# A change to a kernel

A Trainium2 kernel in raw Bass. Each change is traced through the code before it is run; then its result is given, and at the end why.

## The inputs

From the reference program:

~~~python
D_MODEL = 1024
BATCH = 1
SEQ = 256
DEPTH = 2
GRID_W = 64
CTX_LEN = 256
N_MIXERS = 4
Q_BLOCK = 128
ROPE_BASE = 10000.0
EPS = 1e-6
ADA_CHUNKS = 6
RET_HEADS = 4
RET_DK = D_MODEL // RET_HEADS
RET_DV = 2 * RET_DK
RET_CHUNK = 128
DIFF_HEADS = 8
DIFF_DH = D_MODEL // (2 * DIFF_HEADS)
DIFF_DV = 2 * DIFF_DH
NA_HEADS = 16
NA_DH = D_MODEL // NA_HEADS
NA_WIN_H = 8
NA_WIN_W = 16
MLA_HEADS = 16
MLA_Q_RANK = 256
MLA_KV_RANK = 128
MLA_NOPE = 64
MLA_ROPE = 32
MLA_V = 64
MLA_QK = MLA_NOPE + MLA_ROPE
FFN_HIDDEN = -(-8 * D_MODEL // (3 * 256)) * 256
N_MIXERS_2 = 2
D_FF = 4 * D_MODEL
CONV_WIDTH = 31
CONV_DIM = D_MODEL
MLSTM_INNER = 2 * D_MODEL
MLSTM_HEADS = 4
MLSTM_HEAD_DIM = MLSTM_INNER // MLSTM_HEADS
QKV_CONV_WIDTH = 5
CHUNK = 128
N_A = (DEPTH + 1) // 2
N_B = DEPTH // 2
ALPHA = (2 * DEPTH) ** 0.25
BETA = (8 * DEPTH) ** -0.25
LN_EPS = 1e-5
_drawn_inputs = setup_inputs
def setup_inputs(seed=0):
    out = dict(first_inputs(seed))
    for name, value in second_inputs(seed + 1).items():
        if name != "x":
            out[name + "_2"] = value
    return out
def setup_inputs(seed=0):
    import zlib
    import numpy as np
    out = dict(_drawn_inputs(seed))
    spreads = {}
    factors = {'ret_norm_g': 8.0,
     'diff_q_norm_g': 8.0,
     'diff_k_norm_g': 8.0,
     'diff_lambda': 8.0,
     'diff_subln_g': 24.052,
     'ada_b_2': 2.995,
     'conv_b_pw1_2': 8.0,
     'conv_b_dw_2': 8.0,
     'conv_ln_g_2': 35.719,
     'conv_ln_b_2': 41.824,
     'conv_b_pw2_2': 22.635,
     'ml_b_conv_2': 8.0,
     'ml_b_o_2': 26.115,
     'ml_gn_g_2': 28.546,
     'ml_skip_2': 28.586}
    for name, (base, spread) in spreads.items():
        noise = np.random.default_rng([zlib.crc32(name.encode()), seed]).standard_normal(out[name].shape)
        drawn = base * np.exp(spread * noise) if base else spread * noise
        out[name] = __import__('jax').numpy.asarray(drawn.astype(out[name].dtype))
    for name, factor in factors.items():
        out[name] = (out[name] * factor).astype(out[name].dtype)
    return out
~~~

## The kernel

This version passes the check below. Parts that the changes do not touch are left out, as marked.

~~~python
import math
from contextlib import ExitStack
import numpy as np
import concourse.bass as bass
from concourse import mybir
P = 128
D = 1024
LAT = 256
CTX = 256
TOK = LAT + CTX
DC = D // P
GRID_W = 64
# ... lines 13 to 80 left out
SHARED = {"conv_w_hi_done": ("decay_exp", RET_HEADS),
# ... lines 82 to 100 left out
          "f1_raw": ("d_max", 33),
# ... lines 102 to 104 left out
          "zn_turned": ("d_tr", 17),
# ... lines 106 to 148 left out
def program(nc, weights, ada, c_rows_d, x_t, ctx2_t, vecs_d, consts_d, ret_rope_d, ret_decay_d, diff_tab_d, lam_d,
# ... lines 150 to 155 left out
    MUL, ADD, SUB, MAX, MIN = ALU.mult, ALU.add, ALU.subtract, ALU.max, ALU.min
    ctx = ExitStack()
    with ctx:
# ... lines 159 to 169 left out
        TMP = at("tmp", [P, 2560], TMP_AT)
        IDENT = at("ident", [P, P], CONST_AT)
        ONES = at("ones", [P, P], CONST_AT + 512)
# ... lines 173 to 175 left out
        FUSE = at("fuse", [P, 6 * DC], FUSE_AT)
# ... lines 177 to 196 left out
        RSTAT = at("ret_stat", [P, 64], H_AT + 30 * K)
# ... lines 198 to 219 left out
        DCOL = at("diff_col", [P, 256], ARENA + 88 * K)
# ... lines 221 to 264 left out
        FRAW = [TMP[:, 1024 * t:1024 * (t + 1)].rearrange("p (c n) -> p c n", c=DC) for t in range(2)]
# ... lines 266 to 289 left out
        GT = X[0:32, 5:7, LAT:TOK]
# ... lines 291 to 323 left out
        def S(name):
            held = SHARED[name][0] if name in SHARED else name
            if held not in sems:
                sems[held] = ctx.enter_context(nc.semaphore(held))
            return sems[held]
        def N(name, n):
            return (SHARED[name][1] if name in SHARED else 0) + n
# ... lines 331 to 364 left out
        class Chain:
            def __init__(self, eng, sem):
                self.eng, self.sem, self.at = eng, sem, 0
            def __call__(self, ins):
                self.at = self.at + 1
                ins.then_inc(self.sem, 1)
# ... lines 371 to 483 left out
        def _(pool):
# ... lines 485 to 505 left out
            for g in range(3):
                for i in range(4):
# ... lines 508 to 512 left out
                    elif i < 2:
# ... lines 514 to 562 left out
            for h in range(ML_HEADS):
                if h == 1:
                    pool.wait_ge(S("head_done"), 2)
                elif h == 3:
# ... lines 567 to 580 left out
        def _(pe):
# ... lines 582 to 648 left out
            def rms_steps(i, q, j):
# ... lines 650 to 653 left out
                elif i == DC - 1:
# ... lines 655 to 659 left out
            def ln_steps(i, j, xbase):
# ... lines 661 to 665 left out
                elif i >= 3:
# ... lines 667 to 776 left out
            for g in range(4):
                for k in range(DC):
# ... lines 779 to 781 left out
                    for b in range(4):
# ... lines 783 to 785 left out
                        elif k == 0 and b == 0:
# ... lines 787 to 817 left out
            def ret_turn(h, t):
# ... lines 819 to 822 left out
                elif h or t:
# ... lines 824 to 1084 left out
                last.then_inc(S("y_tok"), 1)
            def turn_normed():
                for t in range(2):
                    turn_over(2 + 2 * t, 0)
                    pe.wait_ge(S("zn_dve"), N("zn_dve", t + 1))
                    pe.wait_ge(S("zn_act"), N("zn_act", t + 1))
                    for c in range(DC):
                        last = nc.tensor.transpose(PS[4 + 2 * t + c // 4][:, c % 4 * P:(c % 4 + 1) * P],
                                                   ZD[:, t, c // 4, c % 4 * P:(c % 4 + 1) * P], IDENT[:, :])
                        if c % 4 == 3:
                            last.then_inc(S("zn_turned"), 1)
            def mlp(j, T, q, m, xbase):
                if j:
                    turn_normed()
                    turn_over(3, 0)
                mhi, mlo = (MHI, MLO) if j == 0 else (MHI1, MLO1)
                for n, (ph_in, ph_out, done) in enumerate(MLP_PARTS[j]):
                    before = done + 8 * (2 * j + n)
                    gemm_rows(ph_in, T, m, ["mlp_free"], granted=before, upd0=xbase + 8 if n else None,
                              half=None if j or n else (2, lambda k: ln_between(k, q)),
                              ahead=2 if j else LOOKAHEAD)
                    def relu_left(o, n=done + COUNT[ph_in] - 8):
                        pe.wait_ge(S("m_relu_done"), n + o + 1)
                    if j:
                        out_tokens(done + COUNT[ph_in] - 8, before + 8)
                    elif n:
                        half_cols(ph_out, mhi, mlo, "mlp_free", before + 8, relu_left, 3, 2,
                                  lambda i: ln_steps(i, 3, xbase + 16))
                    else:
                        gemm_cols(ph_out, T, mhi, mlo, "mlp_free", before + 8, relu_left)
            mlp(0, TOK, 5, 5, 32 + 0)
            g0 = FIRST["up"]
            def up_bank(kind, t):
                return (t if kind == "x" else MLC + t) % 4
            def up_bank_left(kind, t):
                u = t - 4 if kind == "x" else MLC + t - 4
                if 0 <= u < MLC:
                    pe.wait_ge(S("up_free"), u + 1)
                elif u >= MLC:
                    pe.wait_ge(S("z_free"), u - MLC + 1)
            def wg(jc, n):
                return XR[:, 3 + jc // 8, LAT + 32 * (jc % 8):LAT + 32 * (jc % 8) + n]
            half_rows(g0, range(LOOKAHEAD), 6, 3, lambda k: ln_between(k, 6))
            for n in range(LOOKAHEAD, COUNT["up"]):
                kind, t = UP[n]
                slot = (g0 + n) % SLOTS
                if (kind, t) == ("g", 0):
                    pe.wait_ge(S("wg_lo_done"), N("wg_lo_done", 1))
                pe.wait_ge(S("w_lo_done"), g0 + n + 1)
                if kind == "g":
                    jc, ih = t // 2, t % 2
                    for half in range(2):
                        bank = PS[4 + 2 * ih + half]
                        whi, wlo = w(slot, 512 * half, 512)
                        if jc < MLC - 1:
                            mm(bank[0:32, :], wg(jc, 32), whi, start=jc == 0, stop=False)
                            last = mm(bank[0:16, :], wg(jc, 16), wlo, start=False, stop=False)
                        else:
                            mm(bank[0:16, :], wg(jc, 16), wlo, start=False, stop=False)
                            last = mm(bank[0:32, :], wg(jc, 32), whi, start=False, stop=True)
                else:
                    T = TOK if kind == "x" else LAT
                    up_bank_left(kind, t)
                    for k in range(DC):
                        last = split_mm(PS[up_bank(kind, t)][:, 0:T], w(slot, k * P, P),
                                        (HHI[:, k, 0:T], HLO[:, k, 0:T]), k == 0, k == DC - 1)
                last.then_inc(S("tile_done"), 1)
            def quarter(ph, g, ready, free, between):
                of_keys = ph == "ml_k"
                for k in range(MLC):
                    tile = FIRST[ph] + 8 * g + k // 2
# ... lines 1156 to 1162 stand in the diff
                        if of_keys:
                            last = split_mm(PS[4 * (g % 2) + b][:, :], w(tile % SLOTS, k % 2 * 512 + b * P, P),
                                            (XMHI[:, k, :], XMLO[:, k, :]), k == 0, k == MLC - 1)
                        else:
                            last = split_mm(PS[4 * (g % 2) + b][:, :], (XMHI[:, k, part], XMLO[:, k, part]),
                                            w(tile % SLOTS, k % 2 * 512, 512), k == 0, k == MLC - 1)
                        if k == MLC - 1 and b < 3:
                            last.then_inc(S("bank_done"), 1)
                    if k % 2:
                        last.then_inc(S("tile_done"), 1)
                    between(k)
            def gate_product(n, f, bank, hi, lo, first, last):
                a = LAT + 32 * (f % 8)
                both, high = (XR[:, GATE_ROWS[n][f // 8], a:a + m] for m in (32, 16))
                if last:
                    mm(PS[bank][0:16, :], high, lo, start=False, stop=False)
                    ins = mm(PS[bank][0:32, :], both, hi, start=False, stop=True)
                else:
                    mm(PS[bank][0:32, :], both, hi, start=first, stop=False)
                    ins = mm(PS[bank][0:16, :], high, lo, start=False, stop=False)
                ins.then_inc(S("gate_mm"), 1)
            def turn_values(g, k, at):
                bank = 4 * (g % 2)
                i = k - at - 1
                if 0 <= i < 4:
                    f = 4 * g + i
                    if f == 0:
                        pe.wait_ge(S("gw_lo"), N("gw_lo", 1))
                    pe.wait_ge(S("vt_lo"), N("vt_lo", f + 1))
                    gate_product(0, f, bank + 1, VHI[:, :], VLO[:, :], i == 0, i == 3)
                i = k - at
                if 0 <= i < 4:
                    f = 4 * g + i
                    if i == 0:
                        pe.wait_ge(S("v_done"), 4 * (g + 1))
                    for t in range(4):
                        last = nc.tensor.transpose(PS[bank][:, t * P:(t + 1) * P], MV[:, t, f * P:(f + 1) * P], IDENT[:, :])
                    last.then_inc(S("vt_tr"), 1)
            def turn_sums(k):
                if k == 0:
                    pe.wait_ge(S("g_copied_dve"), N("g_copied_dve", 2))
                    pe.wait_ge(S("g_copied_act"), N("g_copied_act", 2))
                    for f in range(MLC):
                        last = nc.tensor.transpose(PS[7][:, 32 * f:32 * f + 32], GSUM[0:32, f * P:(f + 1) * P],
                                                   IDENT[0:32, 0:32])
                    last.then_inc(S("g_turned"), 1)
            def nothing(k):
                pass
            def v_free(b, g):
                if g == 0:
# ... lines 1213 to 1228 stand in the diff
            def q_gates(k):
                if k == 3:
                    pe.wait_ge(S("gw_lo"), N("gw_lo", 3))
                    pe.wait_ge(S("o_add"), 16)
                if 3 <= k < 11:
                    for f in (2 * (k - 3), 2 * (k - 3) + 1):
                        pe.wait_ge(S("xc_lo_done"), f + 1)
                        gate_product(2, f, 5, XMHI[:, f, :], XMLO[:, f, :], f == 0, f == MLC - 1)
            def k_gates(g, k):
                if k == 3:
                    pe.wait_ge(S("k_done"), 4 * (g + 1))
                    pe.wait_ge(S("k_lo"), N("k_lo", 4 * (g + 1)))
                if 3 <= k < 7:
                    o = k - 3
                    gate_product(1, 4 * g + o, 4 * (g % 2) + 1, KHI[:, o, :], KLO[:, o, :], o == 0, o == 3)
            def k_ready(k):
                pe.wait_ge(S("xc_lo_done"), k + 1)
            def k_free(b, g):
                if b == 0:
                    if g == 0:
                        pe.wait_ge(S("o_add"), 12)
                    else:
                        pe.wait_ge(S("gate_acc"), 4 + g)
            for g in range(4):
                quarter("ml_k", g, k_ready, lambda b, g=g: k_free(b, g),
                        (lambda k, g=g: k_gates(g - 1, k)) if g else q_gates)
            def gate_rows(k):
                k_gates(3, k)
                if k == 8:
                    pe.wait_ge(S("gate_acc"), 9)
                    for g in range(2):
                        mm(PS[6 + g][0:36, :].rearrange("p (a n) -> p a n", a=2), vec("gate_sel", 36 * g, 36)[0:32, :], GT,
                           start=True, stop=True).then_inc(S("gate_rows"), 1)
            def row_copies(k):
                if k == 10:
                    pe.wait_ge(S("rows_done"), 1)
                    pe.wait_ge(S("q_done"), 2)
                    pe.wait_ge(S("q_done_act"), N("q_done_act", 2))
                    gate_columns()
                if k == 11:
                    pe.wait_ge(S("sel_in"), N("sel_in", 16))
                if 11 <= k < 15:
                    gate_row_spread(2 * (k - 11))
                    gate_row_spread(2 * (k - 11) + 1)
            def gate_columns():
                for d in range(2):
                    part = slice(32 * d, 32 * d + 4)
                    for j in range(6):
                        if d:
                            row = ROWS[part, R_DIFF_BACK if j < 4 else R_COL_BACK, (j % 4) * P:(j % 4 + 1) * P]
                        else:
                            a = (CTX if j < 2 or j >= 4 else 0) + (j % 2) * P
                            row = ROWS[part, R_DIFF if j < 4 else R_NEG, a:a + P]
                        last = mm(PS[3 * d][:, (d * 6 + j) * 4:(d * 6 + j) * 4 + 4], row, IDENT[part, part],
                                  start=True, stop=True)
                    last.then_inc(S("ml_cols"), 1)
            def gate_row_spread(n):
                h, d = n // 2, n % 2
                part = slice(32 * d, 32 * d + 4)
                row = ROWS[part, R_COL_BACK, LAT:2 * LAT] if d else ROWS[part, R_MAX, CTX:TOK]
                if n >= 2:
                    pe.wait_ge(S("rb_copy"), n - 1)
                mm(PS[1 + n % 2][:, 0:LAT], ROWS[part, R_SEL, h * P:(h + 1) * P], row,
                   start=True, stop=True).then_inc(S("rb_mm"), 1)
            for g in range(2):
                pe.wait_ge(S("gate_acc"), 8 + g)
                if g:
                    pe.wait_ge(S("rows_read"), N("rows_read", 1))
                for k in range(MLC):
                    tile = FIRST["ml_q"] + 16 * g + k
# ... lines 1299 to 1323 left out
            for h in range(ML_HEADS):
# ... lines 1325 to 1331 left out
                def den(count):
                    for _ in range(min(count, len(dens))):
                        n, d, t, i, j, end = dens.pop(0)
                        ins = mm(PS[4 + h % 2][:, n:n + 1], MPT(h, d)[:, j, t * P:(t + 1) * P], ONES[:, 0:1],
                                 start=i == 0, stop=end)
                        if not dens:
                            ins.then_inc(S("ml_den"), 1)
# ... lines 1339 to 1349 left out
            def turn_h(f):
# ... lines 1351 to 1353 left out
                elif f >= 2:
# ... lines 1355 to 1400 left out
        def _(act):
            def f(out, in_, func, **kw):
                return nc.scalar.activation(out, in_, func, **kw)
# ... lines 1404 to 1416 left out
            def std(q, T, bank, ln=0):
                act.wait_ge(S("sq_used"), DC * (q + 1))
                f(tmp(2, T), PS[bank][:, 0:T], ACT.Sqrt, scale=1.0 / D, bias=vec("eps", ln)).then_inc(S("std_done"), 1)
# ... lines 1420 to 1427 left out
            def h_hi(m, T, shift):
                for c in range(DC):
                    act.wait_ge(S("raw_done"), m * DC + c + 1)
                    for st, cols in STREAMS[:T // LAT]:
                        last = f(HHI[:, c, cols], hbuf(c)[:, cols], ACT.Identity, bias=shift(c, st))
# ... lines 1433 to 1443 left out
            def lat_root(bank, j, ln):
                act.wait_ge(S("lat_used"), N("lat_used", DC * (j + 1)))
                f(tmp(2)[:, L_COLS], PS[bank][:, L_COLS], ACT.Sqrt, scale=1.0 / D, bias=vec("eps", ln))\
                    .then_inc(S("lat_std"), 1)
            def ctx_root(q, ln):
                act.wait_ge(S("sq_used"), DC * (q + 1))
                f(tmp(2)[:, C_COLS], PS[3][:, C_COLS], ACT.Sqrt, scale=1.0 / D, bias=vec("eps", ln))\
                    .then_inc(S("std_done"), 1)
            def lat_h_hi(c, j, shift):
                act.wait_ge(S("lat_raw"), N("lat_raw", DC * j + c + 1))
                f(HHI[:, c, L_COLS], hbuf(c)[:, L_COLS], ACT.Identity, bias=shift(c, 0)).then_inc(S("lat_hi"), 1)
            def ctx_h_hi(m, shift, high=None):
                for c in range(DC):
                    act.wait_ge(S("raw_done"), m * DC + c + 1)
                    f(HHI[:, c, C_COLS], hbuf(c)[:, C_COLS], ACT.Identity, bias=shift(c, 1)).then_inc(S("h_hi_done"), 1)
# ... lines 1459 to 1499 left out
            def fused_shift(c, st):
                return FUSE[:, 2 * DC + 2 * c + st:2 * DC + 2 * c + st + 1]
            def log_sigmoid(q, a, e, u, l, weights=None):
# ... lines 1503 to 1505 left out
                f(e, a, ACT.Exp, scale=-1.0).then_inc(S("ls_exp"), 1)
# ... lines 1507 to 1548 left out
            def ret_exps(h):
                if h:
                    act.wait_ge(S("decay_used"), h)
                for n, col in enumerate((h, 4 + h, h, 4 + h)):
                    last = f(RET_EXP[:, n, :], tmp(n), ACT.Exp, scale=LG[:, col:col + 1])
# ... lines 1554 to 1558 left out
            def ret_normed(h, t):
# ... lines 1560 to 1563 left out
                f(ON[:, t % 2, :], PS[3 + t][:, :], ACT.Identity, scale=RSTAT[:, st + 10:st + 11],
                  bias=RSTAT[:, st + 11:st + 12]).then_inc(S("on_done"), 1)
# ... lines 1566 to 1603 left out
            def ffn(layer, T, q, m, x0):
# ... lines 1605 to 1626 left out
                for t in range(FFN_C):
                    hi_ahead("ffn1_out", t, t)
                    c = t - CTX2_AT
                    if 0 <= c < DC:
                        act.wait_ge(S("c4_raw"), N("c4_raw", c + 1))
                        f(HHI[:, c, C_COLS], hbuf(c)[:, C_COLS], ACT.Identity, bias=shift(c, 1)).then_inc(S("c4_hi"), 1)
# ... lines 1633 to 1640 left out
            def d_roots(g, part):
                act.wait_ge(S("dtok_sum"), 4 * g + 2 * part + 2)
                cols = d_root(g, 2 * part, 2)
                f(cols, cols, ACT.Sqrt, scale=1.0 / DIFF_DH, bias=vec("eps", 0)).then_inc(S("dtok_std"), 1)
# ... lines 1645 to 1673 left out
            def d_exps(u):
                for m in range(2):
# ... lines 1676 to 1679 left out
                    f(DE[:, u % 2, m, :], PS[D_SCORE[u % 2][m]][:, :], ACT.Exp, scale=-1.0,
                      bias=DCOL[:, col:col + 1], accum_out=(D_S0, D_S1)[m][:, u:u + 1]).then_inc(S("d_exp"), 1)
# ... lines 1682 to 1693 left out
            def do_high(i):
# ... lines 1695 to 1697 left out
                f(DOHI[:, heads[0]:heads[0] + n, :].rearrange("p h n -> p (h n)"), PS[bank][:, 0:n * LAT], ACT.Copy,
                  scale=DCOL[:, 1:2]).then_inc(S("do_hi_done"), 1)
# ... lines 1700 to 1726 left out
            def conv_diag(p):
                if p >= 2:
                    act.wait_ge(S("conv_pe_done"), p - 1)
                for j in range(PE_TAPS[p]):
                    tap = p * CONV_W + CONV_W - PE_TAPS[p] + j
                    f(CDHI[:, p % 2, j, :], IDENT[:, :], ACT.Copy, scale=vec("w_dw", tap))
                    last = f(CDLO[:, p % 2, j, :], IDENT[:, :], ACT.Copy, scale=WDLO[:, tap:tap + 1])
                last.then_inc(S("conv_diag_done"), 1)
            act.wait_ge(S("conv_w_lo_done"), N("conv_w_lo_done", 1))
            for t in range(16):
# ... lines 1737 to 1740 left out
                if t % 2 == 0:
# ... lines 1742 to 1744 left out
                    f(tmp(3 + p % 2), PS[3 * (p % 2)][:, :], ACT.Sigmoid, bias=vec("b_pw1", 8 + p))\
                        .then_inc(S("pw1_gate_free"), 1)
                else:
# ... lines 1748 to 1753 left out
                    for j in range(ACT_TAPS):
                        acc = CACC[:, 2 * (p % 2) + j, :].rearrange("p (r w) -> p r w", w=GRID_W)
                        f(acc, conv_rows(CIN, p, j), ACT.Identity, scale=vec("w_dw", p * CONV_W + j),
                          bias=vec("b_dw", p) if j == 0 else 0.0).then_inc(S("conv_first"), 1)
# ... lines 1758 to 1760 left out
            for c in range(DC):
# ... lines 1762 to 1764 left out
                own(f(tmp(c % 2), CZ[:, c, :], ACT.Silu, scale=vec("conv_ln_g", c), bias=vec("conv_ln_b", c)))
                f(HHI[:, c, :], tmp(c % 2), ACT.Copy).then_inc(S("cz_hi_done"), 1)
            weights_only("pw2", 1)
            def mlp(j, T, q, m, ln):
                if j == 0:
                    ln_halves("pw2", q, m, 2, ln, fused_shift)
# ... lines 1771 to 1786 left out
                if j == 0:
                    ln_halves(ph_out, q + 1, m + 1, 3, ln + 1, fused_shift)
                    return
                f(CELL[:, 1:2], ONES[:, 0:1], ACT.Sqrt)
                for t in range(2):
                    act.wait_ge(S("tok_var"), N("tok_var", t + 1))
                    f(ZCOL[:, t, 2:3], ZCOL[:, t, 1:2], ACT.Sqrt, bias=vec("eps", 1)).then_inc(S("tok_std"), 1)
            mlp(0, TOK, 5, 5, 1)
            for n in range(COUNT["up"]):
# ... lines 1796 to 1806 left out
                elif kind == "z":
# ... lines 1808 to 1816 left out
            def x_conv(k):
# ... lines 1818 to 1822 left out
                f(XC[:, k, 0:LAT], M_ACC[:, 0:LAT], ACT.Silu, bias=vec("ml_b_conv", k))
                f(XC[:, k, LAT:TOK], M_ACC[:, ML_CTX:ML_CTX + CTX], ACT.Silu, bias=vec("ml_b_conv", k))\
# ... lines 1825 to 1923 left out
                if k >= 29:
                    ml_exps(0, k - 29)
            q_copies(1)
            hi_ahead("ml_q", 31, 31)
            for h in range(1, ML_HEADS):
                for d in range(2):
                    ml_exps(h, d)
            act.wait_ge(S("ml_scores_done"), ML_HEADS)
            for g in range(2):
                for c in range(DC):
                    last = f(GDIAG[:, DC * g + c, :], IDENT[:, :], ACT.Copy, scale=mod(3, (2, 5)[g], c, 0))
            last.then_inc(S("g_diag"), 1)
            f(CELL[:, 1:2], ONES[:, 0:1], ACT.Sqrt)
            def gn_root(q, heads):
                act.wait_ge(S("ret_var"), 17 + q)
                var = gn_part(GN_VAR, heads)
                f(var, var, ACT.Sqrt).then_inc(S("ret_std"), 1)
            def gn_normed(q, heads):
                act.wait_ge(S("ret_nmr"), 17 + q)
                for h in heads:
                    z = MH[:, 0, 512 * h:512 * (h + 1)]
                    f(z, z, ACT.Identity, scale=GN_RSTD[:, h:h + 1], bias=GN_NMR[:, h:h + 1]).then_inc(S("hn_done"), 1)
            gn_root(0, range(3))
            gn_normed(0, range(3))
            def copy_gate_row(n):
                act.wait_ge(S("g_rows"), N("g_rows", n + 1))
                f(gate_row(n // 2, n % 2), halves(PS[(0, 2, 1, 3)[n]][:, :]), ACT.Copy).then_inc(S("g_copied"), 1)
            def y_hi(c):
                act.wait_ge(S("ml_y_raw"), c + 1)
                f(MYHI[:, c, :], tmp(c % 4, LAT), ACT.Copy).then_inc(S("ml_y_hi"), 1)
            y_hi(0)
            y_hi(1)
            for n in range(2):
                copy_gate_row(n)
            gn_root(1, range(3, 4))
            y_hi(2)
            gn_normed(1, range(3, 4))
            for c in range(3, 8):
                y_hi(c)
            hi_ahead("down", 0, 0)
            for t in range(COUNT["down"] - 1):
                if t + 1 < COUNT["down"] - 1:
                    hi_ahead("down", t + 1, t + 1)
                if t < 4:
                    y_hi(8 + 2 * t)
                    y_hi(9 + 2 * t)
                if t == 1:
                    for n in range(2, 4):
                        copy_gate_row(n)
            def down_root(t):
                act.wait_ge(S("down_var"), N("down_var", t + 1))
                f(ZCOL[:, t, 2:3], ZCOL[:, t, 1:2], ACT.Sqrt, bias=vec("eps", 1)).then_inc(S("down_std"), 1)
            def down_normed(t):
                act.wait_ge(S("down_nmr"), N("down_nmr", t + 1))
                f(ZD[:, t, 1, :], ZD[:, t, 1, :], ACT.Identity, scale=ZCOL[:, t, 3:4], bias=ZCOL[:, t, 0:1])\
                    .then_inc(S("zn_act"), 1)
            def fused_gain(c):
                return FUSE[:, 2 * c:2 * c + 1]
            def turned(t, c):
                return PS[4 + 2 * t + c // 4][:, c % 4 * P:(c % 4 + 1) * P]
            def first_hi(b):
                act.wait_ge(S("zn_turned"), N("zn_turned", b + 1))
                for c in range(4 * b, 4 * b + 4):
                    last = f(HHI[:, c, 0:P], turned(0, c), ACT.Identity, scale=fused_gain(c), bias=fused_shift(c, 0))
                last.then_inc(S("f0_hi"), 1)
            down_root(0)
            down_normed(0)
            first_hi(0)
            down_root(1)
            down_normed(1)
# ... lines 1994 to 2000 stand in the diff
        def _(dve):
            V = nc.vector
            own = Chain(dve, S("dve_own"))
            def lo(n, slot):
                dve.wait_ge(S("w_hi_done"), n + 1)
                V.tensor_tensor(WLO[:, slot, :], RAW[:, slot, :], WHI[:, slot, :].bitcast(F32), SUB)\
                    .then_inc(S("w_lo_done"), 1)
            def lo_ahead(ph, t, s):
                n0 = FIRST[ph] + LOOKAHEAD
                lo(t + n0, (n0 + s) % SLOTS)
            def ada_product(a, tile, area):
                junk, _, rows = area
                for st in range(2):
                    ins = V.scalar_tensor_tensor(junk[:, :] if st == 0 else tile, tile, 1.0, rows[:, st, :], MUL, MUL,
                                                 accum_out=MOD[:, bass.ds(a * 2 + st, 1)])
                return ins
            def ada_tile(t, i, s, body, g0, area):
                dve.wait_ge(ada_full[s % 2], i * (8 * body) + 16 * ((g0 + s) // 2 + 1))
                if g0 or not isinstance(t, int) or t:
                    dve.wait_ge(S("ada_used"), t + g0)
                ada_product(t + (g0 + ADA_FIRST), area[1][:, s % 2, :], area).then_inc(S("ada_used"), 1)
            def ada_finish(a0, a1):
                for st in range(2):
                    own(V.tensor_tensor(MOD[:, 2 * a0 + st:2 * a1:2], MOD[:, 2 * a0 + st:2 * a1:2],
                                        vec("ada_b", a0, a1 - a0), ADD))
                for a in range(a0, a1, DC):
                    if a // DC % 6 in (1, 4):
                        own(V.tensor_scalar(MOD[:, 2 * a:2 * (a + DC)], MOD[:, 2 * a:2 * (a + DC)], 1.0, None, ADD))
            def rows_back(n):
                dve.wait_ge(S("c_rows_back"), 16 * n)
            def weights_only(ph, n_ada=0, g0=0, area=None, less=0):
                def both(t, i, s):
                    lo_ahead(ph, t, s)
                    ada_tile(t, i, s, SLOTS, g0, area)
                tiles(dve, n_ada, SLOTS, both)
                tiles(dve, COUNT[ph] - less - n_ada, SLOTS, lambda t, i, s: lo_ahead(ph, t + n_ada, s + n_ada))
            def early_ada(ph, n_ada, g0, area, a0, a1):
                for t in range(COUNT[ph] - 1):
                    lo_ahead(ph, t, t)
                    for a in ADA_AT[ph][t]:
                        ada_tile(a, 0, a, n_ada, g0, area)
                        if a == n_ada - 1:
                            dve.wait_ge(S("ada_used"), g0 + n_ada)
                            ada_finish(a0, a1)
            def last_weight(ph):
                lo_ahead(ph, COUNT[ph] - 1, COUNT[ph] - 1)
            def inverse_row(cols):
                row, turned = tmp(2)[:, cols], tmp(3)[:, cols]
                own(V.transpose(turned, row))
                col = turned.rearrange("p (b c) -> p b c", c=32)[:, :, 0:1]
                own(V.reciprocal(col, col))
                own(V.transpose(row, col.broadcast_to([P, col.shape[1], 32])))
            def inverse_std(q, T):
                dve.wait_ge(S("std_done"), q + 1)
                inverse_row(slice(0, T))
            def modulate(m, T, scale, shift, normed=True):
                for c in range(DC + 1):
                    if c < DC:
                        if c >= 4:
                            dve.wait_ge(S("h_lo_done"), m * DC + c - 3)
                        for st, cols in streams(T):
                            if normed:
                                last = V.scalar_tensor_tensor(hbuf(c)[:, cols], X[:, c, cols], scale(c, st),
                                                              tmp(2)[:, cols], MUL, MUL)
                            else:
                                last = V.tensor_scalar(hbuf(c)[:, cols], X[:, c, cols], scale(c, st), None, MUL)
                        last.then_inc(S("raw_done"), 1)
                    g = c - 1
                    if g >= 0:
                        dve.wait_ge(S("h_hi_done"), m * DC + g + 1)
# ... lines 2071 to 2114 left out
            def lat_raw(c, j, scale):
                if c >= 4:
                    dve.wait_ge(S("lat_lo"), N("lat_lo", DC * j + c - 3))
                V.scalar_tensor_tensor(hbuf(c)[:, L_COLS], X[:, c, L_COLS], scale(c, 0), tmp(2)[:, L_COLS], MUL, MUL)\
# ... lines 2119 to 2123 left out
            def ctx_modulate(m, scale, shift, low=None):
                for c in range(DC + 1):
                    if c < DC:
                        if c >= 4:
                            dve.wait_ge(S("h_lo_done"), m * DC + c - 3)
                        V.scalar_tensor_tensor(hbuf(c)[:, C_COLS], X[:, c, C_COLS], scale(c, 1), tmp(2)[:, C_COLS],
# ... lines 2130 to 2137 left out
            def rms_halves(ph, q, m, j, x0, layer, gate, scale, shift, low=None):
# ... lines 2139 to 2147 left out
                for c in range(DC + 1):
                    if c < DC:
                        lat_raw(c, j, scale)
# ... lines 2151 to 2160 left out
                ctx_modulate(m, scale, shift, low)
            def ln_halves(ph, q, m, j, ln, layer, gate, scale, shift):
# ... lines 2163 to 2181 left out
                for c in range(5):
                    if c < 4:
                        lat_raw(c, j, scale)
# ... lines 2185 to 2191 left out
                for c in range(4, DC + 1):
                    if c < DC:
                        lat_raw(c, j, scale)
# ... lines 2195 to 2198 left out
                ctx_modulate(m, scale, shift)
# ... lines 2200 to 2362 left out
            def ffn(layer, T, q, m, x0):
# ... lines 2364 to 2370 left out
                def tile(t, i, s, t0=0):
# ... lines 2372 to 2374 left out
                    if s % 2:
                        p = i * 4 + (s // 2 + t0 // 2)
                        raw = tmp(s // 2 % 2, T)
                        dve.wait_ge(S("tile_done"), t + (FIRST[ph] + t0 + 1))
                        dve.wait_ge(S(f"ffn{layer}_a_free"), p + 5)
                        V.tensor_tensor(raw, PS[s % 8][:, 0:T], tmp(3 + s // 2 % 2, T), MUL)\
                            .then_inc(S(f"ffn{layer}_g_free"), 1)
                        dve.wait_ge(S("f_hi_done"), p + (FFN_C * layer + 1))
                        V.tensor_tensor(flo[:, p, 0:T], raw, fhi[:, p, 0:T].bitcast(F32), SUB)\
# ... lines 2384 to 2394 left out
                else:
                    tiles(dve, COUNT[ph], 8, tile)
                    rows_back(5)
                    scale, shift = mods(2, 0)
                    dve.wait_ge(S("x_in"), 16)
                    for t in range(FFN_C):
# ... lines 2401 to 2408 left out
                        if 0 <= c < DC:
                            V.tensor_scalar(hbuf(c)[:, C_COLS], X[:, c, C_COLS], scale(c, 1), None, MUL)\
# ... lines 2411 to 2419 left out
                    for c in range(DC):
# ... lines 2421 to 2430 left out
                        V.tensor_scalar(hbuf(c)[:, L_COLS], X[:, c, L_COLS], scale(c, 0), None, MUL).then_inc(S("raw_done"), 1)
# ... lines 2432 to 2596 left out
            for p in range(DC):
# ... lines 2598 to 2607 left out
                for j in range(ACT_TAPS, CONV_W - PE_TAPS[p]):
# ... lines 2609 to 2612 left out
                    ins = V.scalar_tensor_tensor(acc, x_j, w_j, acc, MUL, ADD)
                    own.at += 1
                    ins.then_inc(S("dve_own"), 1)
# ... lines 2616 to 2632 left out
            def norm_gains(g, b, j, layer, first):
                a = layer * 2 * ADA_TILES
                sc, sh = (MOD[:, a + 2 * DC * k:a + 2 * DC * (k + 1)] for k in (first + 1, first))
                gain, bias = vec(g, 8 * j, DC), vec(b, 8 * j, DC)
                f_gain, f_bias = FUSE[:, 0:2 * DC], FUSE[:, 2 * DC:4 * DC]
                a_gain, a_bias = FUSE[:, 4 * DC:5 * DC], FUSE[:, 5 * DC:6 * DC]
                for st in range(2):
                    V.tensor_tensor(f_gain[:, st::2], sc[:, st::2], gain, MUL)
                    V.tensor_tensor(f_bias[:, st::2], sc[:, st::2], bias, MUL)
                V.tensor_scalar(a_gain, gain, ALPHA, None, MUL)
                own(V.tensor_scalar(a_bias, bias, ALPHA, None, MUL))
# ... lines 2644 to 2649 left out
                for st, cols in STREAMS:
                    g = mod(2, 2, c, st)
                    own(V.tensor_tensor(FUSE[:, 0:1], vec("b_pw2", c), g, MUL))
                    last = V.tensor_scalar(X[:, c, cols], X[:, c, cols], ALPHA, FUSE[:, 0:1], MUL, ADD)
                    own(last)
            norm_gains("ln1_g", "ln1_b", 0, 2, 3)
            for t in range(3, COUNT["pw2"] - 2):
                lo_ahead("pw2", t, t)
            def tok_sum(z, g, t, half, rest):
                z = z[:, t, half, :]
                own(V.tensor_tensor(halves(z), halves(PS[2 * t + half][:, :]), gate_row(g, half), MUL))
                own(V.tensor_tensor(z, z, rest, ADD))
            def tok_stats(z, t, half):
                own(V.bn_stats(ZSTAT[:, t, 6 * half:6 * half + 6], z[:, t, half, :]))
            def turned(t, half):
                return PS[4 + 2 * t + half][:, :]
            def tok_var(t):
                V.bn_aggr(ZCOL[:, t, 0:2], ZSTAT[:, t, :]).then_inc(S("tok_var"), 1)
            def tok_centered(t, half):
                z = ZTOK[:, t, half, :]
                V.scalar_tensor_tensor(z, z, ZCOL[:, t, 0:1], LNROWS[:, 2, 512 * half:512 * half + 512], SUB, MUL)
            def tok_out(t, half):
                z = ZTOK[:, t, half, :]
                V.scalar_tensor_tensor(z, z, ZCOL[:, t, 3:4], LNROWS[:, 3, 512 * half:512 * half + 512], MUL, ADD)\
                    .then_inc(S("tok_out"), 1)
            def tok_rstd(t):
                dve.wait_ge(S("tok_std"), N("tok_std", t + 1))
                own(V.reciprocal(ZCOL[:, t, 3:4], ZCOL[:, t, 2:3]))
            def tok_norm():
                for t in range(2):
                    dve.wait_ge(S("y_tok"), N("y_tok", t + 1))
                    tok_sum(ZTOK, 1, t, 1, ZD[:, t, 1, :])
                    tok_stats(ZTOK, t, 1)
                    tok_var(t)
                    dve.wait_ge(S("tok_var"), N("tok_var", t + 1))
                    for half in range(2):
                        tok_centered(t, half)
                    tok_rstd(t)
                    for half in range(2):
                        tok_out(t, half)
            def mlp_residual(t, half):
                z, cols = ZD[:, t, half, :], slice(512 * half, 512 * half + 512)
                own(V.scalar_tensor_tensor(z, z, ALPHA, LNROWS[:, 0, cols], MUL, MUL))
                own(V.scalar_tensor_tensor(z, LNROWS[:, 1, cols], ALPHA, z, MUL, ADD))
            def down_norm(t):
                tok_sum(ZD, 0, t, 1, turned(t, 1))
                tok_stats(ZD, t, 1)
                V.bn_aggr(ZCOL[:, t, 0:2], ZSTAT[:, t, :]).then_inc(S("down_var"), 1)
                dve.wait_ge(S("down_var"), N("down_var", t + 1))
                dve.wait_ge(S("down_std"), N("down_std", t + 1))
                own(V.reciprocal(ZCOL[:, t, 3:4], ZCOL[:, t, 2:3]))
                own(V.scalar_tensor_tensor(ZCOL[:, t, 0:1], ZCOL[:, t, 0:1], -1.0, ZCOL[:, t, 3:4], MUL, MUL))
                dve.sem_inc(S("down_nmr"), 1)
                V.tensor_scalar(ZD[:, t, 0, :], ZD[:, t, 0, :], ZCOL[:, t, 3:4], ZCOL[:, t, 0:1], MUL, ADD)\
                    .then_inc(S("zn_dve"), 1)
            def down_features():
                gain, bias = FUSE[:, 0:2 * DC], FUSE[:, 2 * DC:4 * DC]
                def raw(t, c):
                    return V.tensor_scalar(FRAW[t][:, c, :], turned(t, c // 4)[:, c % 4 * P:(c % 4 + 1) * P],
                                           gain[:, 2 * c:2 * c + 1], bias[:, 2 * c:2 * c + 1], MUL, ADD)
                def low(g):
                    part = slice(2 * g, 2 * g + 2)
                    dve.wait_ge(S("f1_hi"), N("f1_hi", g + 1))
                    V.tensor_tensor(HLO[:, part, P:LAT], FRAW[1][:, part, :], HHI[:, part, P:LAT].bitcast(F32), SUB)\
                        .then_inc(S("h_lo_done"), 2)
                for b in range(2):
                    part = slice(4 * b, 4 * b + 4)
                    dve.wait_ge(S("f0_hi"), N("f0_hi", b + 1))
                    for c in range(4 * b, 4 * b + 4):
                        last = raw(0, c)
# ... lines 2720 to 2728 stand in the diff
                f_gain, f_bias = FUSE[:, 0:2 * DC], FUSE[:, 2 * DC:4 * DC]
                def gain_of(c, st):
                    return f_gain[:, 2 * c + st:2 * c + st + 1]
                def bias_of(c, st):
                    return f_bias[:, 2 * c + st:2 * c + st + 1]
                if half is not None:
                    ph, n, gate = half
                    ln_halves(ph, q, m, n, ln, 2, gate, gain_of, bias_of)
                    return
                layer_norm(ln, q, T, X)
                modulate(m, T, gain_of, bias_of)
            def keep_x(c, T):
                own(V.tensor_tensor(X[:, c, 0:T], X[:, c, 0:T], tmp(2, T), MUL))
                a_gain, a_bias = FUSE[:, 4 * DC:5 * DC], FUSE[:, 5 * DC:6 * DC]
                own(V.tensor_scalar(X[:, c, 0:T], X[:, c, 0:T], a_gain[:, c:c + 1], a_bias[:, c:c + 1], MUL, ADD))
            def weights_and_keep(ph, T, n_ada, g0, area, first_banks):
                for t in range(COUNT[ph]):
                    lo_ahead(ph, t, t)
                    if t == COUNT[ph] - 1:
                        first_banks()
                    if t < n_ada:
                        ada_tile(t, 0, t, SLOTS, g0, area)
                    if 4 <= t < 4 + DC:
                        keep_x(t - 4, T)
            def mlp(j, T, q, m, ln, x0):
                layer = 2 + j
                if j:
                    down_features()
                    lo_ahead("down", 15, 15)
                else:
                    norm_modulate(ln, q, m, T, ("pw2", 2, 2))
                for n, (ph, ph_out, done) in enumerate(MLP_PARTS[j]):
                    before = done + 8 * (2 * j + n)
                    def tile(t, i, s):
                        lo_ahead(ph, t, s)
                        if j == 0:
                            ada_tile(t, i, s, 8, 120 + 32 * n, AREA_F)
                        raw, r = tmp(s % 2, T), tmp(3 + s % 2, T)
                        dve.wait_ge(S("m_relu_done"), t + (done + 1))
                        dve.wait_ge(S("mlp_free"), t + (before + 7))
                        V.tensor_tensor(raw, r, r, MUL).then_inc(S("m_sq_done"), 1)
                    if j == 0 and n == 0:
                        rows_back(6)
                    tiles(dve, COUNT[ph], 8, tile)
                    if j == 0 and n == 0:
                        dve.wait_ge(S("ada_used"), 136)
                        ada_finish(136, 144)
                        weights_and_keep(ph_out, T, 16, 136, AREA_F,
                                         lambda: residual(ph_out, T, layer, 5, x0, range(LOOKAHEAD)))
                    elif j == 0:
                        def both(t, i, s):
                            lo_ahead(ph_out, t, s)
                            ada_tile(t, i, s, SLOTS, 168, AREA_F)
                        tiles(dve, 8, SLOTS, both)
                        dve.wait_ge(S("ada_used"), 176)
                        ada_finish(144, 192)
                        norm_gains("ln2_g", "ln2_b", 0, 3, 0)
                        for t in range(8, COUNT[ph_out] - 2):
                            lo_ahead(ph_out, t, t)
                    else:
                        dve.wait_ge(S("ln_rows_in"), N("ln_rows_in", 16))
                        for t in range(COUNT[ph_out] - LOOKAHEAD):
                            lo_ahead(ph_out, t, t)
                            if 4 <= t < 8:
                                mlp_residual((t - 4) // 2, t % 2)
                            if t == 18:
                                dve.wait_ge(S("tile_done"), FIRST[ph_out] + MLP_HALF_C)
                            if t in (18, 21):
                                tok_sum(ZTOK, 1, t // 3 - 6, 0, ZD[:, t // 3 - 6, 0, :])
                            if t in (19, 22):
# ... lines 2799 to 2806 left out
            for n in range(COUNT["up"]):
# ... lines 2808 to 2820 left out
                elif kind == "z" and t >= DC:
# ... lines 2822 to 2831 left out
            def gate_add(n, mms, bank):
                dve.wait_ge(S("gate_mm"), mms)
                part = PS[bank][0:32, :].rearrange("p (a n) -> p a n", a=2)
                if n == 0:
                    ins = V.tensor_scalar(GT, part, vec("b_gate")[0:32, :], None, ADD)
                else:
                    ins = V.tensor_tensor(GT, part, GT, ADD)
                ins.then_inc(S("gate_acc"), 1)
                dve.wait_ge(S("gate_acc"), n + 1)
            def conv_chunk(k):
# ... lines 2842 to 2847 left out
                for j in range(ML_TAPS):
# ... lines 2849 to 2851 left out
                    elif j < ML_TAPS - 1:
# ... lines 2853 to 3098 left out
            for t in range(COUNT["down"] - 1):
# ... lines 3100 to 3109 left out
                if t in (9, 11):
                    tok_sum(ZD, 0, t // 2 - 4, 0, turned(t // 2 - 4, 0))
# ... lines 3112 to 3252 left out
~~~

## The check

Each version is built for the chip and then run in the instruction-level simulator with its race detector on. The run must end, and the outputs must be finite and agree with the reference within bounds. A version can fail by a data race, a semaphore race, a deadlock, NaN or inf, wrong values, a read of memory that it has not written, or a refusal by the build. The simulator fills memory that was never written with NaN and refuses most reads of bytes that still belong to an earlier tile.

## Change 1, to the kernel above

~~~diff
--- before.py
+++ after.py
@@ -1156,7 +1156,7 @@
                     if k % 2 == 0:
                         pe.wait_ge(S("w_lo_done"), tile + 1)
                     ready(k)
-                    for b in range(4):
+                    for b in (0, 2, 3, 1) if k == 0 else range(4):
                         if k == 0:
                             free(b)
                         part = slice(b * P, (b + 1) * P)
@@ -1213,16 +1213,16 @@
                     pe.wait_ge(S("z_free"), MLC - 4 + b + 1)
                 elif g == 1 and b == 0:
                     pe.wait_ge(S("g_added"), N("g_added", 1))
-                elif b == 0:
+                elif g > 1 and b == 1:
                     pe.wait_ge(S("gate_acc"), g - 1)
             for g in range(4):
                 quarter("ml_v", g, nothing, lambda b, g=g: v_free(b, g),
                         (lambda k, g=g: turn_values(g - 1, k, 11)) if g else turn_sums)
             for g in range(4):
                 def o_free(b, g=g):
-                    if b == 0 and g < 2:
+                    if b == 1 and g < 2:
                         pe.wait_ge(S("gate_acc"), 3 + g)
-                    elif b == 0:
+                    elif b == 0 and g >= 2:
                         pe.wait_ge(S("o_add"), 4 * (g - 1))
                 gemm_tokens("ml_o", g, 16, XMHI, XMLO, 2, 4 * (g % 2), o_free,
                             nothing if g else lambda k: turn_values(3, k, 2))
@@ -1994,7 +1994,12 @@
             first_hi(1)
             hi_ahead("down", 15, 15)
             for g in range(4):
-                act.wait_ge(S("f1_raw"), N("f1_raw", g + 1))
+                if g % 2 == 0:
+                    act.wait_ge(S("zn_turned"), N("zn_turned", 2 + g // 2 + 1))
+                    for c in (2 * g + 2, 2 * g + 3):
+                        ins = f(FRAW[1][:, c, :], turned(1, c), ACT.Identity, scale=fused_gain(c), bias=fused_shift(c, 0))
+                    own(ins)
+                    act.wait_ge(S("f1_raw"), N("f1_raw", g // 2 + 1))
                 f(HHI[:, 2 * g:2 * g + 2, P:LAT], FRAW[1][:, 2 * g:2 * g + 2, :], ACT.Copy).then_inc(S("f1_hi"), 1)
             mlp(1, LAT, 7, 7, 3)
         @block.vector
@@ -2720,9 +2725,8 @@
                     own(last)
                     V.tensor_tensor(HLO[:, part, 0:P], FRAW[0][:, part, :], HHI[:, part, 0:P].bitcast(F32), SUB)
                     dve.wait_ge(S("zn_turned"), N("zn_turned", 2 + b + 1))
-                    for g in (2 * b, 2 * b + 1):
-                        raw(1, 2 * g)
-                        raw(1, 2 * g + 1).then_inc(S("f1_raw"), 1)
+                    raw(1, 4 * b)
+                    raw(1, 4 * b + 1).then_inc(S("f1_raw"), 1)
                     for g in (2 * b, 2 * b + 1):
                         low(g)
             def norm_modulate(ln, q, m, T, half=None):
~~~

### Trace

1. The hunks in order.
- Hunk 1 (PE, `quarter`): at `k == 0` the banks are visited as 0, 2, 3, 1. It touches `PS[4 * (g % 2) + b]` and the order of `free(b)` for ml_v, ml_k and any other caller.
- Hunk 2a (`v_free`): the wait on `gate_acc >= g - 1` moves from b == 0 to b == 1, for g > 1.
- Hunk 2b (`o_free`): the wait on `gate_acc >= 3 + g` moves from b == 0 to b == 1 for g < 2. The `o_add` wait stays at b == 0 for g >= 2.
- Hunk 3 (ScalarE): for g = 0 and 2 it waits on `zn_turned`, writes `FRAW[1][:, c, :]` from `turned(1, c)` for c = 2g+2, 2g+3, calls `own`, and waits on `f1_raw >= g // 2 + 1`.
- Hunk 4 (VectorE, `down_features`): it computes only `raw(1, 4b)` and `raw(1, 4b+1)`, with one `f1_raw` increment per b.

2. Banks and counts of hunks 3 and 4. `turned(t, c)` is `PS[4 + 2*t + c // 4]`, so t = 1 gives PS[6] for c = 0..3 and PS[7] for c = 4..7. `turn_normed` increments `zn_turned` after c = 3 and c = 7 of each t. With base 17 that gives 18 (PS[4]), 19 (PS[5]), 20 (PS[6]), 21 (PS[7]). ScalarE at g = 0 waits for N(3) = 20 and at g = 2 for N(4) = 21. Both match the banks it reads.

3. `f1_raw` counts. VectorE now increments twice, to 34 and 35 on base 33. ScalarE waits for N(1) = 34 at g = 0 and N(2) = 35 at g = 2, and both are reached. `f1_raw` is held on `d_max`. Whether another name shares `d_max` with a base that counted four increments lies in left-out lines.

4. Coverage of `FRAW[1]`. VectorE writes chunks 0, 1, 4, 5 and ScalarE writes 2, 3, 6, 7, so all eight are written. `fused_gain(c)` is `FUSE[:, 2c]` and `fused_shift(c, 0)` is `FUSE[:, 2*DC + 2c]`, the same columns as `gain` and `bias` in `raw`. The values agree. The HHI copy at g = 1 reads chunks 2, 3 after `own(ins)`. `low(1)` reads them after `f1_hi >= N(2)`, which follows them on ScalarE. No unwritten bytes are read.

5. Deadlock? VectorE b = 0 waits on `f0_hi` N(1) and `zn_turned` 20, raises `f1_raw`, then waits on `f1_hi` 1 and 2. ScalarE raises `f0_hi` twice before the loop, then needs only `zn_turned` 20 and `f1_raw` 34. For b = 1 the pattern repeats with 21 and 35. There is no cycle in these lines.

6. Can ScalarE and VectorE read PS[6] at the same time?
- ScalarE at g = 0: after `act.wait_ge(zn_turned, 20)` it reads PS[6] columns 256..511 (c = 2, 3), all 128 partitions.
- VectorE at b = 0: after `dve.wait_ge(zn_turned, 20)` it reads PS[6] columns 0..255 (c = 0, 1), all 128 partitions.
- ScalarE's wait on `f1_raw` 34, the only signal that VectorE's reads have finished, stands after its own two PS[6] reads.
- VectorE's waits before `raw(1, 0)` are `f0_hi` N(1), raised in `first_hi(0)` long before the loop, and `zn_turned`. Its first wait on later ScalarE work is `f1_hi` in `low(0)`, after its reads.
- ScalarE's earlier waits (`down_var`, `down_nmr`) come from `down_norm`, which precedes `down_features`. `hi_ahead("down", 15, 15)` has a left-out body, and VectorE's matching `lo_ahead("down", 15, 15)` follows `down_features`.

No printed line orders the two pairs of reads. The Trainium skill, page "PSUM — Partial Sum Buffer", states that two engines on one bank and quadrant at once raise `PSUM_COLLISION`. That includes a ScalarE read against a VectorE read, and disjoint columns of the bank. This is a bank conflict.

7. The second trip, PS[7]. ScalarE at g = 2 reads columns 256..511 after `zn_turned` 21 and after its g = 1 copy. VectorE at b = 1 reads columns 0..255 after `low(1)` (`f1_hi` N(2), that same g = 1 copy), `f0_hi` N(2), four `raw(0, c)` and `zn_turned` 21. ScalarE again waits on `f1_raw` 35 only after reading. The same unordered pair occurs. The old code had VectorE alone on PS[6] and PS[7], and its shared reads of PS[4] and PS[5] are separated by `f0_hi`.

8. The new ScalarE write into TMP columns 1024..2047. In the old code VectorE was the first writer of these bytes, after its own earlier uses. ScalarE's write follows `down_nmr` N(2), late in VectorE's `down_norm(1)`. ScalarE's own reads of `tmp(c % 4, LAT)` in `y_hi` come earlier on its queue. The definition of `tmp` and ScalarE's `own` are left out, although `own` is used in the ScalarE block at the Silu line.

9. Hunk 1, accumulation. Each b has its own bank, `first` is `k == 0` per bank, and a `first_mm` clears only its own bank. The `bank_done` and `tile_done` increments fall at k = MLC-1 and odd k, where the order is unchanged. For ml_k, `k_free` waits at b == 0, still first. For ml_v g = 0, `z_free >= MLC - 4 + b + 1` gives offsets 1, 3, 4, 2, and each bank is preceded by its own count.

10. Hunk 2a, ml_v g = 2, banks 0..3. Group 0's `turn_values` ran during g = 1 at k = 11..15. It waited on `v_done >= 4` (group 0's four banks evacuated), transposed into PS[0] and accumulated gate products in PS[1]. PS[2] and PS[3] are covered by the `v_done` wait. PS[1] is now written last, behind `gate_acc >= 1`. PS[0] loses that wait. Its last transpose is f = 3 at k = 14, and at k = 15 PE waits on `vt_lo >= N(4)` before the gate product. The producers of `vt_lo` and the readers of PS[0] are left out, so this cannot be closed from the printed lines. At g = 3 the same holds for PS[4] and PS[5] with `gate_acc >= 2`.

11. Hunk 2b. ml_o g = 0 uses base bank 0, and `gate_acc >= 3` is group 2's gate add out of PS[1]. g = 1 uses base bank 4, and `gate_acc >= 4` is group 3's out of PS[5]. The wait now stands before bank b = 1, the bank it protects. Bank b = 0 rests on `vt_lo` as in step 10. The body of `gemm_tokens`, and how it calls the free function, is left out.

12. Weighing. The `f1_raw` counts, coverage and values hold, and no cycle is printed. The PE hunks show no fault in the printed lines, though the release of bank 0 rests on unseen `vt_lo` producers. The fault shown by printed lines is the unordered ScalarE and VectorE reads of PS[6], then PS[7]. The lack of ordering holds on every schedule. The forecast is a data race, reported as a PSUM bank conflict at the first reads of PS[6] after `zn_turned` reaches 20.

Verdict before the run: it fails with a data race (chance of passing: 10 in 100).

### Result

The version failed with a data race.

~~~text
PsumBankConflict: PSUM bank conflict (core 0): DVE READ(bank6) and the earlier Activation READ(bank6) both use PSUM bank 6, partitions 0-31, and nothing orders them: the earlier instruction is Activation instruction #1592 and engine DVE is only synchronized with Activation instructions through #1585.
Prior Instruction I-20722 : ACT Activation out=[dt.float32@tmp_55_set+1408:[[2560, 128], [1, 128]]] in=[dt.float32@bank6_set+384:[[512, 128], [1, 128]], dt.float32@fuse_60_set+22:[[48, 128], [1, 1]], dt.float32@fuse_60_set+6:[[48, 128], [1, 1]], 0] func=ActivationFunctionType.Identity  update:S[act_own]++1
Current Instruction I-26663 : DVE TensorScalarPtr wait:S[d_tr]>=20 out=[dt.float32@tmp_55_set+1024:[[2560, 128], [1, 128]]] in=[dt.float32@bank6_set:[[512, 128], [1, 128]], dt.float32@fuse_60_set:[[48, 128], [1, 1]], dt.float32@fuse_60_set+16:[[48, 128], [1, 1]]] op0=AluOpType.mult reverse0=False op1=AluOpType.add reverse1=False apply_transpose=False is_tensor_scalar_addr=False is_scalar_tensor_tensor=False is_tensor_tensor_scan=False negate_second_output=False 
~~~

## Trying a fix

Step 6 of the trace found this. ScalarE's #1592 reads bank6+384, chunk 3; the waiting TensorScalarPtr at `d_tr` 20 is `raw(1, 0)`, and VectorE knows ScalarE only through #1585. The repair takes `f1_raw` before ScalarE's reads, which mends PS[7] too.

~~~diff
--- before.py
+++ after.py
@@ -1997,8 +1997,8 @@
                 if g % 2 == 0:
                     act.wait_ge(S("zn_turned"), N("zn_turned", 2 + g // 2 + 1))
+                    act.wait_ge(S("f1_raw"), N("f1_raw", g // 2 + 1))
                     for c in (2 * g + 2, 2 * g + 3):
                         ins = f(FRAW[1][:, c, :], turned(1, c), ACT.Identity, scale=fused_gain(c), bias=fused_shift(c, 0))
                     own(ins)
-                    act.wait_ge(S("f1_raw"), N("f1_raw", g // 2 + 1))
                 f(HHI[:, 2 * g:2 * g + 2, P:LAT], FRAW[1][:, 2 * g:2 * g + 2, :], ACT.Copy).then_inc(S("f1_hi"), 1)
             mlp(1, LAT, 7, 7, 3)
~~~

`f1_raw` 34 and 35 now place VectorE's reads of PS[6] and PS[7] before ScalarE's. VectorE raises each count before it needs the matching `f1_hi`, so no cycle arises, and 35 follows `low(1)`. Coverage is unchanged. Two risks remain: another name on `d_max` that relied on four increments, and a later fault that the stop hid. The `ml_v` and `ml_o` phases come before this point, so their reordered waits have probably been exercised already. A pass is likely. Chance of passing: 83 in 100.

The patched version passed the check.

The run confirms that `f1_raw` before ScalarE's reads cures the fault in PS[6], and PS[7] in the same loop; the patched version was not run on a chip. ScalarE keeps its half of the chunks. The patch gives up the overlap of the two engines' reads in each bank, and the copy for g = 0 and 2 still waits for `own(ins)`. The PE hunks passed with it.

## Why change 1 failed

The deciding rule comes from the Trainium skill, page "PSUM — Partial Sum Buffer": two engines may not touch one bank and quadrant unordered, even with two reads of disjoint columns. Before the change VectorE was the only reader of `turned(1, c)`, so its queue was enough. That page measures `PSUM_COLLISION` and wrong read data on trn2, so a chip would be harmed too whenever the two reads overlap in time.

The trace in hindsight. Step 6 decided it, and the message bears it out. The PS[7] pair of step 7 was not reached in the failing run; the patched version orders both pairs. Steps 3, 8, 10 and 11 rested on left-out lines. The patched version keeps the two `f1_raw` increments, ScalarE's write into TMP, the bank order and the moved `gate_acc` waits, so those doubts close in the simulator. For step 8 this holds with ScalarE's write now behind `f1_raw`.

To carry over. When a PSUM evacuation is split between ScalarE and VectorE by columns, compute the bank of each part. Parts in one bank and quadrant need an order between the two engines' reads, by a semaphore from one to the other or by a chain of waits through another engine; a shared wait on the producer does not order them, and neither does a wait that stands after the read.
